# A change to a kernel

A Trainium2 kernel in Tile for eight cores. Each change is traced through the code before it is run; then its result is given, and at the end why.

## The inputs

From the reference program:

~~~python
D_MODEL = 1024
BATCH = 1
SEQ = 1024
DEPTH = 1
CTX_LEN = 256
GRID_W = 64
MIX_WIDTH = D_MODEL
POOL_WIDTH = MIX_WIDTH // 2
POOL_GROUPS = 4
POOL_GROUP_W = POOL_WIDTH // POOL_GROUPS
POOL_WINDOWS = (2, 4, 8, 16)
GLA_WIDTH = MIX_WIDTH - POOL_WIDTH
GLA_HEADS = 4
GLA_DV = GLA_WIDTH // GLA_HEADS
GLA_DK = GLA_DV // 2
GLA_QK = GLA_HEADS * GLA_DK
GATE_RANK = 16
GATE_NORM = 16.0
CHUNK = 32
N_EXPERTS = 16
N_GROUPS = 4
EXPERTS_PER_GROUP = N_EXPERTS // N_GROUPS
TOP_K = 2
D_EXPERT = D_MODEL // 2
MOE_BLOCK = 128
N_MOD = 6
EPS = 1e-6
IN_SPLITS = (POOL_WIDTH, POOL_WIDTH + GLA_QK, POOL_WIDTH + 2 * GLA_QK,
             POOL_WIDTH + 2 * GLA_QK + GLA_WIDTH, POOL_WIDTH + 2 * GLA_QK + 2 * GLA_WIDTH)
IN_WIDTH = IN_SPLITS[-1] + 2 * GATE_RANK
kernel_name = "hybrid_pool_gla_moe_prefix_dit"
_drawn_inputs = setup_float32
def setup_float32(seed: int = 0) -> dict:
    key = jax.random.key(0)
    ks = jax.random.split(key, 22)
    nrm = lambda kk, shape, scale: scale * jax.random.normal(kk, shape, jnp.float32)
    return {
        "x": nrm(ks[0], (BATCH, SEQ, D_MODEL), 1.0),
        "c": nrm(ks[1], (BATCH, D_MODEL), 1.0),
        "ctx": nrm(ks[2], (BATCH, CTX_LEN, D_MODEL), 1.0),
        "c_ctx": nrm(ks[3], (D_MODEL,), 1.0),
        "w_mod": nrm(ks[4], (DEPTH, D_MODEL, N_MOD * D_MODEL), 0.5 * D_MODEL ** -0.5),
        "b_mod": nrm(ks[5], (DEPTH, N_MOD * D_MODEL), 0.02),
        "norm1": 1.0 + nrm(ks[6], (DEPTH, D_MODEL), 0.05),
        "norm2": 1.0 + nrm(ks[7], (DEPTH, D_MODEL), 0.05),
        "w_in": nrm(ks[8], (DEPTH, D_MODEL, IN_WIDTH), D_MODEL ** -0.5),
        "w_gk2": nrm(ks[9], (DEPTH, 2, GATE_RANK, GLA_QK), GATE_RANK ** -0.5),
        "b_gk": nrm(ks[10], (DEPTH, 2, GLA_QK), 0.5),
        "w_pool": nrm(ks[11], (DEPTH, POOL_GROUPS, POOL_GROUP_W, POOL_GROUP_W), POOL_GROUP_W ** -0.5),
        "pool_scale": 1.0 + nrm(ks[12], (DEPTH, POOL_WIDTH), 0.1),
        "gla_gain": 1.0 + nrm(ks[13], (DEPTH, GLA_DV), 0.05),
        "w_out": nrm(ks[14], (DEPTH, MIX_WIDTH, D_MODEL), MIX_WIDTH ** -0.5),
        "w_router": nrm(ks[15], (D_MODEL, N_EXPERTS), D_MODEL ** -0.5),
        "router_bias": nrm(ks[16], (N_EXPERTS,), 0.01),
        "w1": nrm(ks[17], (DEPTH, N_EXPERTS, D_MODEL, D_EXPERT), D_MODEL ** -0.5),
        "w3": nrm(ks[18], (DEPTH, N_EXPERTS, D_MODEL, D_EXPERT), D_MODEL ** -0.5),
        "w2": nrm(ks[19], (DEPTH, N_EXPERTS, D_EXPERT, D_MODEL), D_EXPERT ** -0.5),
        "norm_f": 1.0 + nrm(ks[20], (D_MODEL,), 0.05),
    }
def setup_float32(seed=0):
    import zlib
    import numpy as np
    out = dict(_drawn_inputs(seed))
    spreads = {}
    factors = {'ctx': 4.025, 'c_ctx': 4.714, 'gla_gain': 3.256}
    for name, (base, spread) in spreads.items():
        noise = np.random.default_rng([zlib.crc32(name.encode()), seed]).standard_normal(out[name].shape)
        drawn = base * np.exp(spread * noise) if base else spread * noise
        out[name] = __import__('jax').numpy.asarray(drawn.astype(out[name].dtype))
    for name, factor in factors.items():
        out[name] = (out[name] * factor).astype(out[name].dtype)
    return out
def setup_inputs():
    return {k: jnp.asarray(v).astype(jnp.bfloat16) for k, v in setup_float32(0).items()}
~~~

## The kernel

This version passes the check below. Parts that the changes do not touch are left out, as marked.

~~~python
import numpy as np
import ml_dtypes
from concourse import mybir, bass
from concourse.libnrt import PhysicalAddress, get_dma_mask_from_physical, logical_to_physical_core_id
ALL = ("core_a", "core_b", "hbm")
GRP = [list(range(8))]
BF = mybir.dt.bfloat16
F32 = mybir.dt.float32
OP = mybir.AluOpType
AF = mybir.ActivationFunctionType
AX = mybir.AxisListType
CAP = 40
GROUPS = ((0, 16), (16, 16), (32, 8))
# ... lines 14 to 33 left out
def _tables():
# ... lines 35 to 37 left out
    ident = np.eye(128)
# ... lines 39 to 52 left out
    early = np.concatenate([ident, np.ones((128, 128))], 1)
# ... lines 54 to 68 left out
def kernel(tc, ins, outs):
    nc = tc.nc
    V, A, T, G, S = nc.vector, nc.scalar, nc.tensor, nc.gpsimd, nc.sync
    out = outs[0]
    early_np, late_np, rows_np, cols_np = _tables()
    early_d = nc.inline_tensor(early_np, name="early_tab")
    late_d = nc.inline_tensor(late_np, name="late_tab")
    rows_d = nc.inline_tensor(rows_np, name="rows_tab")
    cols_d = nc.inline_tensor(cols_np, name="cols_tab")
    def bc(ap, shape):
        return ap.to_broadcast(shape)
    def after(load, inst):
        tc.add_manual_dep(load.ins, inst.ins.name,
                          mybir.DependencyInfo(mybir.DependencyClass.Sync, mybir.DependencyReason.DATA),
                          reason="load issue order")
    NS = 2 * CAP
    with tc.sbuf_pool(name="rx", bufs=1) as rx, tc.sbuf_pool(name="sb", bufs=1) as sb, \
            tc.sbuf_pool(name="wk", bufs=1) as wk, tc.psum_pool(name="ps", bufs=8) as ps, tc.manual_schedule():
        def bank(shape, dt=F32, name="bank"):
            return ps.tile(shape, dt, tag="b", name=name)
        def warmup(n):
            w = bank([128, 256], name="wb")
            for _ in range(n):
                T.matmul(w[:], ident, early[:], start=True, stop=True)
        def sload(dst, src, eng=None):
            return (eng or S).dma_start(out=dst, in_=src)
        m1g = rx.tile([128, 8, 32], F32, name="m1g")
        m2g = rx.tile([128, 8, 32], F32, name="m2g")
        kvr = rx.tile([128, 8, 2, 2, 33], BF, name="kvr")
        snr = rx.tile([128, 8, 2, 32], BF, name="snr")
        ug = rx.tile([128, 8, 512], BF, name="ug")
# ... lines 100 to 103 left out
        def preload(func, src=None):
            A.activation(warm[:, 1:2], warm[:, 0:1] if src is None else src, func)
        preload(AF.Tanh)
        cp = sb.tile([2, 128], BF, name="cp")
        sload(cp[0:1, :], ins["c"][:, :])
        sload(cp[1:2, :], ins["c_ctx"][:].rearrange("(o p) -> o p", o=1), A)
        xt = sb.tile([128, 1024], BF, name="xt")
# ... lines 111 to 120 stand in the diff
        sload(vp[0:48, :], ins["b_mod"][0, :].rearrange("(a p) -> a p", p=128), G)
        sload(vp[48:56, :], ins["norm1"][0, :].rearrange("(a p) -> a p", p=128), G)
        sload(vp[56:64, :], ins["norm2"][0, :].rearrange("(a p) -> a p", p=128), G)
        sload(vp[64:68, :], ins["pool_scale"][0, :].rearrange("(a p) -> a p", p=128), G)
        winQK = sb.tile([128, 8, 512], BF, tag="W0", name="winQK")
        def load_win(lo, hi, tag, nm):
            t = winQK[:, :, lo - 512:hi - 512] if tag == "W0" else sb.tile([128, 8, hi - lo], BF, tag=tag, name="win" + nm)
            return t, sload(t[:], ins["w_in"][0, :, lo:hi].rearrange("(k p) f -> p k f", p=128))
        winR, _ = load_win(2048, 2080, "WR", "R")
# ... lines 130 to 134 left out
        winK, _ = load_win(768, 1024, "W0", "K")
        late = sb.tile([128, late_np.shape[1]], BF, name="late")
        KST = late[:, 0:256].rearrange("p (d f) -> p d f", d=2)
        KT = late[:, 256:1280].rearrange("p (d f) -> p d f", d=2)
        QT = late[:, 1280:1536].rearrange("p (d f) -> p d f", d=2)
        MASK = late[:, 1536:1792].rearrange("p (d f) -> p d f", d=2)
        TRI = KST[:, 1, :]
        IOTA = late[:, 1792:1792 + CAP]
        mhalf = sb.tile([128, 4], F32, name="mhalf")
# ... lines 144 to 149 stand in the diff
        for g in range(4):
            V.memset(w4[:, g:g + 1], 4.0 - g)
        gates = {}
        wm2 = sb.tile([128, 4096], BF, tag="wm2", name="wm2")
        rowt = sb.tile([128, 64], BF, name="rowt")
        colt = sb.tile([128, 5, 128], BF, name="colt")
        gainb = sb.tile([128, 128], BF, name="gainb")
        wpool = sb.tile([128, 4, 128], BF, name="wpool")
        wr = sb.tile([128, 8, 16], BF, name="wr")
# ... lines 159 to 182 stand in the diff
            free = list(cc.sems)
            def gather(dst, src_, pat, mode):
                r = free.pop(0)
                inc = cc.remote_dma_broadcast_einops(dst, src_, remote_sem=r, **{mode: pat})
                cc.wait_inc(r, inc, acquire=[dst])
            th0 = wk.tile([2, 128], F32, name="th0")
            A.activation(th0[:], cp[:], AF.Tanh, scale=0.5)
# ... lines 190 to 201 left out
            m1 = sb.tile([128, 32], F32, name="m1")
            m1i = V.tensor_copy(m1[:], pm1[:].rearrange("p a b -> p (a b)"))
            after(gates["m1"], m1i)
            gather(m1g[:], m1[:], "R p f -> S p R f", "repeat")
            def rstd_of(ss, n, width, nm):
                m = wk.tile([128, width], F32, name=nm + "_m")
                V.tensor_scalar(m[:], ss, 1.0 / n, 1e-6, OP.mult, OP.add)
                r = sb.tile([128, width], F32, name=nm)
# ... lines 210 to 217 stand in the diff
            rs1 = rstd_of(ss[:], 1024.0, 2, "rs1")
            xn = sb.tile([128, 1024], BF, tag="xn", name="xn")
            V.tensor_scalar(xn[:], xt[:], rs1[:, 0:1], None, OP.mult)
# ... lines 221 to 231 stand in the diff
            V.tensor_copy(vT[:], pv[:])
            bm, n1T, n2T, psT = vT[:, 0:48], vT[:, 48:56], vT[:, 56:64], vT[:, 64:68]
            pxr = bank([128, 8, 128], BF)
            for k in range(8):
                T.transpose(pxr[:, k, :], xt[:, k * 128:(k + 1) * 128], ident)
            warmup(16)
            m1r = wk.tile([128, 16, 2], F32, name="m1r")
            V.tensor_reduce(m1r[:].rearrange("p a b -> p (a b)"), m1g[:].rearrange("p r f -> p f r"), AX.X, OP.add)
            mA = sb.tile([128, 8, 2], F32, name="mA")
            mB = sb.tile([128, 8, 2], F32, name="mB")
            b1 = bc(bm[:, 0:16].rearrange("p (a o) -> p a o", o=1), [128, 16, 2])
            n1p = wk.tile([128, 8, 2], F32, name="n1p")
            V.scalar_tensor_tensor(n1p[:], b1[:, 8:16, :], 1.0, bc(n1T.rearrange("p (a o) -> p a o", o=1), [128, 8, 2]), OP.add, OP.mult)
# ... lines 245 to 270 stand in the diff
            spc = sb.tile([32, 512], BF, name="spc")
            A.activation(spx[:], plx[:], AF.Softplus, scale=-1.0)
# ... lines 273 to 338 stand in the diff
            V.tensor_copy(kT[:], pqk[:, 2:4, :])
            negi = sb.tile([128, 128], BF, name="negi")
# ... lines 341 to 352 stand in the diff
                pb = bank([128, 256])
# ... lines 354 to 392 stand in the diff
                    pp = bank([128, 2, 128])
                    for pair in range(2):
                        c4 = d * 2 + pair
                        for c in range(4):
                            T.matmul(pp[:, pair, c * 32:c * 32 + 32], kts[c4][64 * par:64 * par + 64, c, :],
                                     qts[c4][64 * par:64 * par + 64, 0, c * 32:c * 32 + 32], start=True, stop=True)
# ... lines 399 to 429 stand in the diff
                    for d in range(2):
                        T.matmul(po[par][:, pair, :], qts[d * 2 + pair][64 * par:64 * par + 64, 1, :],
                                 snr[64 * par:64 * par + 64, pair * 4:pair * 4 + 4, d, :], start=False, stop=(d == 1), skip_group_check=True)
            sso = sb.tile([128, 4], F32, name="sso")
            for par in range(2):
                for pair in range(2):
                    jk = wk.tile([128, 128], BF, name="jk")
# ... lines 437 to 442 stand in the diff
                    h = 2 * pair + par
                    V.scalar_tensor_tensor(gl[:, h, :], po[par][:, pair, :], rso[:, h:h + 1], gate[:, h, :], OP.mult, OP.mult)
            mixP = sb.tile([128, 4, 128], BF, name="mixP")
            mixG = sb.tile([128, 4, 128], BF, name="mixG")
# ... lines 447 to 470 left out
            for e in range(2):
                for i, nm in enumerate(("w1", "w3")):
                    t = sb.tile([128, 8, 512], BF, tag=wtag[2 * e + i], name=f"{nm}s{e}")
                    ld = sload(t[:], ins[nm][0, e, :, :].rearrange("(k p) f -> p k f", p=128))
                    if e == 1:
                        gates.setdefault("x", ld)
                    w13s.append(t)
                t = sb.tile([128, 4, 1024], BF, tag=("wm2", "rowm")[e], name=f"w2s{e}")
# ... lines 479 to 505 stand in the diff
                for dch in range(8):
                    for c in range(4):
                        T.matmul(py[dch // 4][:, dch % 4, :], wouth[dch // 4][:, half * 4 + c, (dch % 4) * 128:(dch % 4 + 1) * 128], mx[:, c, :],
                                 start=(half == 0 and c == 0 and dch % 4 == 0), stop=(half == 1 and c == 3), skip_group_check=True)
            x2T = [wk.tile([128, 4, 128], F32, tag=("f2k", "f2k2")[i], name=f"x2T{i}") for i in range(2)]
            sq = [sb.tile([128, 4, 128], BF, tag="xn", name="sq0"), sb.tile([128, 4, 128], BF, tag="cn", name="sq1")]
            x2b = [sb.tile([128, 4, 128], BF, name=f"x2b{i}") for i in range(2)]
            for hf in range(2):
# ... lines 514 to 520 stand in the diff
                T.matmul(plg[:], x2T[k // 4][:, k % 4, :], wr2[:, k, :], start=(k == 0), stop=(k == 7))
            pss = bank([128, 1])
            for k in range(8):
                T.matmul(pss[:], sq[k // 4][:, k % 4, :], ones[:, 0:1], start=(k == 0), stop=(k == 7))
            rs2 = rstd_of(pss[:], 1024.0, 1, "rs2")
            x2n = [sb.tile([128, 512], BF, name=f"x2n{i}") for i in range(2)]
# ... lines 527 to 538 stand in the diff
            V.tensor_tensor(prs[:, :, 0:3], sbz[:, :, 0:3], sbz[:, :, 1:4], OP.add)
            V.tensor_tensor(prs[:, :, 3:5], sbz[:, :, 0:2], sbz[:, :, 2:4], OP.add)
            V.tensor_tensor(prs[:, :, 5:6], sbz[:, :, 0:1], sbz[:, :, 3:4], OP.add)
            gsc = wk.tile([128, 4], F32, name="gsc")
            V.tensor_reduce(gsc[:], prs[:], AX.X, OP.max)
            gmax = wk.tile([128, 1], F32, name="gmax")
# ... lines 545 to 554 left out
            V.tensor_tensor(v16[:], sbz[:], bc(gm[:], [128, 4, 4]), OP.add)
            m8 = wk.tile([128, 8], F32, name="m8")
            V.max(m8[:], v16[:].rearrange("p a b -> p (a b)"))
            V.tensor_copy(rp[:, 0:2], m8[:, 0:2])
            vr = wk.tile([128, 4, 4], F32, name="vr")
            V.match_replace(vr[:].rearrange("p a b -> p (a b)"), rp[:], v16[:].rearrange("p a b -> p (a b)"), BIG)
# ... lines 561 to 567 stand in the diff
            V.scalar_tensor_tensor(posm[:], ppos[:], 1.0, self_, OP.add, OP.mult)
            P = [sb.tile([128, 8, CAP], BF, tag=f"kt{b}", name=f"P{b}") for b in range(2)]
            for b in range(2):
                V.tensor_tensor(P[b][:], bc(IOTA.rearrange("p (o f) -> p o f", o=1), [128, 8, CAP]),
                                bc(posm[:, b * 8:b * 8 + 8].rearrange("p (e o) -> p e o", o=1), [128, 8, CAP]), OP.is_equal)
            warmup(8)
            xsend = [sb.tile([128, 8, 4 * NS], BF, tag=f"xs{i}", name=f"xsend{i}") for i in range(2)]
            for hf in range(2):
                for kk in range(4):
                    k = hf * 4 + kk
                    for b in range(2):
                        pd = bank([128, 4, NS])
                        T.matmul(pd[:].rearrange("p a b -> p (a b)"), x2n[hf][:, kk * 128:(kk + 1) * 128],
                                 P[b][:].rearrange("p e f -> p (e f)"), start=True, stop=True)
                        dst = xsend[hf][:, b * 4:b * 4 + 4, kk * NS:(kk + 1) * NS]
                        if b == 0:
                            V.tensor_scalar(dst, pd[:], A2[:, k:k + 1], sx2[:, k:k + 1], OP.mult, OP.add)
                        else:
                            xi = A.activation(dst, pd[:], AF.Identity, bias=sx2[:, k:k + 1], scale=A2[:, k:k + 1])
# ... lines 587 to 626 stand in the diff
                for hc in range(4):
                    p1 = bank([128, 8, CAP])
                    p3 = bank([128, 8, CAP])
                    for k in range(8):
                        T.matmul(p1[:], w13s[2 * e][:, k, hc * 128:(hc + 1) * 128], xe[k // 4][:, k % 4, e], start=(k == 0), stop=(k == 7))
                    for k in range(8):
                        T.matmul(p3[:], w13s[2 * e + 1][:, k, hc * 128:(hc + 1) * 128], xe[k // 4][:, k % 4, e], start=(k == 0), stop=(k == 7))
                    s1 = wk.tile([128, 8, CAP], BF, name=f"s1{hc % 2}")
# ... lines 635 to 640 stand in the diff
                        pyy = bank([8 * n, 512])
                        for hc in range(4):
                            T.matmul(pyy[:], hTt[j][:, hc].rearrange("p r a -> p (r a)"), w2s[e][:, hc, hf * 512:(hf + 1) * 512], start=(hc == 0), stop=(hc == 3))
                        V.tensor_tensor(ysend[:, hf * 512:(hf + 1) * 512], pyy[:], gx2b[0:8 * n, hf * 512:(hf + 1) * 512], OP.mult)
                    gather(yrt[e][j][:], ysend[:], "R (S a) f -> S (R a) f", "rearrange")
        with tc.collective(replica_groups=GRP, shared_outs=[og[0][:], og[1][:]], sems=2, stream="fin") as cc:
            p3s = [bank([128, 512], name="p3a"), bank([128, 512], name="p3b")]
            ssf = sb.tile([128, 2], F32, name="ssf")
            pn = [wk.tile([128, 512], F32, tag="f2k", name="pn0"), wk.tile([128, 512], F32, tag="f2k2", name="pn1")]
# ... lines 650 to 667 left out
            for arm in tc.SwitchCoreId([mybir.EngineType.Pool]):
# ... lines 669 to 673 left out
                if rank == 0:
                    cc.wait_entry_barrier(synchronizes=[])
                    n = sum(bin(get_dma_mask_from_physical(phys(q), me)).count("1") for q in range(1, 8))
                    for i in range(2):
                        cc.wait_inc(cc.sems[i], n, acquire=[og[i][:]], expected_ns=1500)
                else:
                    pa = PhysicalAddress.from_phys(phys(0), node_id=arm.node_id_4)
                    for i in range(2):
                        cc.remote_dma(og[i][:, rank, :], ot[i][:], remote_sem=cc.sems[i], pid=pa.pnc, routing_id=pa.rid,
# ... lines 683 to 688 left out
~~~

## The check

Each version is built for the chip and then run in the instruction-level simulator with its race detector on. The run must end, and the outputs must be finite and agree with the reference within bounds. A version can fail by a data race, a semaphore race, a deadlock, NaN or inf, wrong values, a read of memory that it has not written, or a refusal by the build. The simulator fills memory that was never written with NaN and refuses most reads of bytes that still belong to an earlier tile. Tile gives a tile its slot at its first write; tiles of one tag take their slots in the order in which the code first writes them, while other ready work may be reordered; a deadlock over slots is found when the kernel is built.

## Change 1, to the kernel above

~~~diff
--- before.py
+++ after.py
@@ -111,10 +111,10 @@
         sload(xt[:], ins["x"][0, :, :])
         wm1 = sb.tile([128, 2048], BF, tag="wm1", name="wm1")
         sload(wm1[:], ins["w_mod"][0, :, 0:2048])
+        early = sb.tile([128, 256], BF, name="early")
+        sload(early[:], early_d[:, :], A)
         ct = sb.tile([32, 1024], BF, name="ct")
         sload(ct[:], ins["ctx"][0, :, :], A)
-        early = sb.tile([128, 256], BF, name="early")
-        sload(early[:], early_d[:, :], A)
         ident = early[:, 0:128]
         ones = early[:, 128:256]
         vp = sb.tile([68, 128], BF, name="vp")
@@ -144,6 +144,10 @@
         V.memset(mhalf[:], -0.5)
         onesf = sb.tile([128, 128], F32, name="onesf")
         V.memset(onesf[:], 1.0)
+        ss = sb.tile([128, 2], F32, name="ss")
+        V.memset(ss[:], 1.0)
+        rT = sb.tile([33, 160], BF, name="rT")
+        V.memset(rT[32:33, :], 1.0)
         rp = sb.tile([128, 8], F32, name="rp")
         V.memset(rp[:], -BIG)
         w4 = sb.tile([128, 4], F32, name="w4")
@@ -159,24 +163,22 @@
         rbias = sb.tile([128, 16], BF, name="rbias")
         wouth = [sb.tile([128, 8, 512], BF, tag=f"og{i}", name=f"wout{i}") for i in range(2)]
         normfb = sb.tile([128, 1024], BF, name="normfb")
+        pid = S.partition_id()
+        gates["m1"] = sload(rowt[:], rows_d[bass.ds(pid, 1), :, :].rearrange("o p f -> (o p) f"))
+        sload(colt[:], cols_d[:, :].rearrange("p (g f) -> p g f", g=5))
         winV, ld = load_win(1024, 1536, "W1", "V")
-        gates["m1"] = ld
         sload(late[:, 0:256], late_d[:, 0:256])
-        pid = S.partition_id()
-        sload(rowt[:], rows_d[bass.ds(pid, 1), :, :].rearrange("o p f -> (o p) f"))
-        sload(colt[:], cols_d[:, :].rearrange("p (g f) -> p g f", g=5))
         winU, _ = load_win(0, 512, "W2", "U")
         winQ, _ = load_win(512, 768, "W0", "Q")
         sload(late[:, 256:], late_d[:, 256:])
         sload(gainb[:], ins["gla_gain"][0:1, :].to_broadcast([128, 128]))
         sload(rbias[:], ins["router_bias"][:].rearrange("(o e) -> o e", o=1).to_broadcast([128, 16]))
-        winG, gates["kv"] = load_win(1536, 2048, "W3", "G")
+        gates["kv"] = sload(wm2[:], ins["w_mod"][0, :, 2048:6144])
         sload(wpool[:], ins["w_pool"][0, :, :, :].rearrange("g c d -> c g d"))
-        sload(wm2[:], ins["w_mod"][0, :, 2048:6144])
         sload(wr[:], ins["w_router"][:, :].rearrange("(k p) f -> p k f", p=128))
+        winG, gates["m2"] = load_win(1536, 2048, "W3", "G")
         for q in range(4):
-            ld = sload(wouth[q // 2][:, :, (q % 2) * 256:(q % 2 + 1) * 256], ins["w_out"][0, :, q * 256:(q + 1) * 256].rearrange("(k p) f -> p k f", p=128))
-            gates.setdefault("m2", ld)
+            sload(wouth[q // 2][:, :, (q % 2) * 256:(q % 2 + 1) * 256], ins["w_out"][0, :, q * 256:(q + 1) * 256].rearrange("(k p) f -> p k f", p=128))
         with tc.collective(replica_groups=GRP, sems=7 + 2 * NJ,
                            shared_outs=[m1g[:], m2g[:], kvr[:], snr[:], ug[:], xrecv[0][:], xrecv[1][:],
                                         *[y[:] for ys in yrt for y in ys]]) as cc:
@@ -210,8 +212,6 @@
                 G.tensor_tensor(r[:], m[:], mhalf[:, 0:width], OP.pow)
                 return r
             junk = wk.tile([128, 1024], BF, tag="junk", name="junk")
-            ss = sb.tile([128, 2], F32, name="ss")
-            V.memset(ss[:], 1.0)
             A.activation(junk[:], xt[:], AF.Square, accum_out=ss[:, 0:1])
             junk2 = wk.tile([32, 1024], BF, tag="junk2", name="junk2")
             V.scalar_tensor_tensor(junk2[:], ct[:], 1.0, ct[:], OP.mult, OP.mult, accum_out=ss[0:32, 1:2])
@@ -221,11 +221,12 @@
             cn = sb.tile([32, 1024], BF, tag="cn", name="cn")
             V.tensor_scalar(cn[:], ct[:], rs1[0:32, 1:2], None, OP.mult)
             warmup(10)
-            px = [bank([128, 4, 160], BF, name=f"px{i}") for i in range(2)]
+            px = [bank([128, 4, 128], BF, name=f"px{i}") for i in range(2)]
+            pcx = bank([128, 8, 32], BF, name="pcx")
             for k in range(8):
                 T.transpose(px[k % 2][:, k // 2, 0:128], xn[:, k * 128:(k + 1) * 128], ident)
             for k in range(8):
-                T.transpose(px[k % 2][:, k // 2, 128:160], cn[:, k * 128:(k + 1) * 128], ident[0:32, 0:32])
+                T.transpose(pcx[:, k, :], cn[:, k * 128:(k + 1) * 128], ident[0:32, 0:32])
             pv = bank([128, 68], F32)
             T.matmul(pv[:], vp[:], ident[0:68, 0:68], start=True, stop=True)
             vT = sb.tile([128, 68], F32, name="vT")
@@ -245,26 +246,29 @@
             V.tensor_tensor(mA[:], m1r[:, 8:16, :], bc(n1T.rearrange("p (a o) -> p a o", o=1), [128, 8, 2]), OP.mult)
             V.tensor_tensor(mA[:], mA[:], n1p[:], OP.add)
             V.tensor_tensor(mB[:], m1r[:, 0:8, :], b1[:, 0:8, :], OP.add)
-            hTk = []
-            for k in range(8):
-                h = sb.tile([128, 160], BF, name=f"hT{k}")
-                pk_ = px[k % 2][:, k // 2, :]
-                for v, sl in enumerate((slice(0, 128), slice(128, 160))):
-                    if k % 2 == 0:
-                        V.tensor_scalar(h[:, sl], pk_[:, sl], mA[:, k, v:v + 1], mB[:, k, v:v + 1], OP.mult, OP.add)
-                    else:
-                        A.activation(h[:, sl], pk_[:, sl], AF.Identity, bias=mB[:, k, v:v + 1], scale=mA[:, k, v:v + 1])
-                hTk.append(h)
+            hx = []
+            for k in range(8):
+                h = sb.tile([128, 128], BF, name=f"hx{k}")
+                pk_ = px[k % 2][:, k // 2, 0:128]
+                if k % 2 == 0:
+                    V.tensor_scalar(h[:], pk_, mA[:, k, 0:1], mB[:, k, 0:1], OP.mult, OP.add)
+                else:
+                    A.activation(h[:], pk_, AF.Identity, bias=mB[:, k, 0:1], scale=mA[:, k, 0:1])
+                hx.append(h)
+            hcf = wk.tile([128, 8, 32], F32, tag="junk2", name="hcf")
+            V.tensor_tensor(hcf[:], pcx[:], bc(mA[:, :, 1:2], [128, 8, 32]), OP.mult)
+            hc_ = sb.tile([128, 8, 32], BF, name="hc_")
+            V.tensor_tensor(hc_[:], hcf[:], bc(mB[:, :, 1:2], [128, 8, 32]), OP.add)
+            xT = sb.tile([128, 8, 128], BF, name="xT")
             pr = bank([32, 160])
             for k in range(8):
-                T.matmul(pr[:], winR[:, k, :], hTk[k][:], start=(k == 0), stop=(k == 7))
-            rT = sb.tile([33, 160], BF, name="rT")
-            V.memset(rT[32:33, :], 1.0)
-            xT = sb.tile([128, 8, 128], BF, name="xT")
-            V.tensor_copy(rT[0:32, :], pr[:])
-            V.tensor_copy(xT[:], pxr[:])
+                T.matmul(pr[:, 0:128], winR[:, k, :], hx[k][:], start=(k == 0), stop=(k == 7))
+            V.tensor_copy(rT[0:32, 0:128], pr[:, 0:128])
             plx = bank([128, 512])
             T.matmul(plx[:], rT[:, 0:128], w2g[:], start=True, stop=True)
+            for k in range(8):
+                T.matmul(pr[:, 128:160], winR[:, k, :], hc_[:, k, :], start=(k == 0), stop=(k == 7))
+            V.tensor_copy(rT[0:32, 128:160], pr[:, 128:160])
             plc = bank([32, 512])
             T.matmul(plc[:], rT[:, 128:160], w2g[:], start=True, stop=True)
             spx = sb.tile([128, 512], BF, name="spx")
@@ -273,66 +277,78 @@
             A.activation(spc[:], plc[:], AF.Softplus, scale=-1.0)
             preload(AF.Exp, spc[0:1, 0:1])
             rowm = sb.tile([128, 64, 64], BF, tag="rowm", name="rowm")
-            def row_matrices(g):
+            for g in range(4):
                 G.tensor_tensor(rowm[:, g * 16:g * 16 + 16, :], bc(colt[:, 4:5, 0:64], [128, 16, 64]),
                                 bc(rowt[:, g * 16:g * 16 + 16].rearrange("p (a o) -> p a o", o=1), [128, 16, 64]), OP.mult)
-            for g in range(2):
-                row_matrices(g)
-            pkc = bank([32, 256])
+            pkvc = bank([128, 6, 32])
+            for m in range(2):
+                for k in range(8):
+                    T.matmul(pkvc[:, m, :], winQK[:, k, 256 + m * 128:384 + m * 128], hc_[:, k, :], start=(k == 0), stop=(k == 7))
             pkx = bank([128, 256])
             for k in range(8):
-                T.matmul(pkx[:], hTk[k][:, 0:128], winK[:, k, :], start=(k == 0), stop=(k == 7))
-            for k in range(8):
-                T.matmul(pkc[:], hTk[k][:, 128:160], winK[:, k, :], start=(k == 0), stop=(k == 7))
+                T.matmul(pkx[:], hx[k][:], winQK[:, k, 256:512], start=(k == 0), stop=(k == 7))
             kvs = sb.tile([128, 8, 2, 2, 33], BF, name="kvs")
             kvw = kvs[:].rearrange("p (a q) x d c -> p x d a q c", a=2)
+            pe = [bank([n, 2, 256], name=f"pe{n}") for n in (128, 32)]
+            for x_, (sp, n) in enumerate(((spx, 128), (spc, 32))):
+                for d in range(2):
+                    T.matmul(pe[x_][:, d, :], KST[0:n, d, 0:n], sp[:, d * 256:(d + 1) * 256], start=True, stop=True)
             ptot = bank([128, 2, 4])
             for x_, (sp, n) in enumerate(((spx, 128), (spc, 32))):
                 for c4 in range(4):
                     T.matmul(ptot[:, x_, c4:c4 + 1], sp[:, c4 * 128:(c4 + 1) * 128], ones[0:n, 0:1], start=True, stop=True)
-            khs = []
-            for x_, (n, sp, pk_) in enumerate(((128, spx, pkx), (32, spc, pkc))):
-                pe = bank([n, 2, 256])
-                for d in range(2):
-                    T.matmul(pe[:, d, :], KST[0:n, d, 0:n], sp[:, d * 256:(d + 1) * 256], start=True, stop=True)
+            eks = []
+            for x_, n in enumerate((128, 32)):
                 ek = wk.tile([n, 2, 256], BF, tag=("ea0", "ek1")[x_], name=f"ek{x_}")
-                A.activation(ek[:], pe[:], AF.Exp, scale=-1.0 / 16.0)
-                kh = wk.tile([n, 2, 256], BF, tag=("ea1", "kh1")[x_], name=f"kh{x_}")
-                V.tensor_tensor(kh[:], ek[:], bc(pk_[:].rearrange("p (o f) -> p o f", o=1), [n, 2, 256]), OP.mult)
-                khs.append(kh)
+                A.activation(ek[:], pe[x_][:], AF.Exp, scale=-1.0 / 16.0)
+                eks.append(ek)
             for x_ in range(2):
                 A.activation(kvw[:, x_, :, :, :, 32],
                              bc(ptot[:, x_, :].rearrange("p (d a o) -> p d a o", d=2, o=1), [128, 2, 2, 4]), AF.Exp, scale=-1.0 / 16.0)
-            pvx = bank([128, 512])
-            pvc = bank([32, 512])
-            for k in range(8):
-                T.matmul(pvx[:], hTk[k][:, 0:128], winV[:, k, :], start=(k == 0), stop=(k == 7))
-            for k in range(8):
-                T.matmul(pvc[:], hTk[k][:, 128:160], winV[:, k, :], start=(k == 0), stop=(k == 7))
-            vx = sb.tile([128, 512], BF, name="vx")
-            vc = sb.tile([32, 512], BF, name="vc")
-            V.tensor_copy(vx[:], pvx[:])
-            A.copy(vc[:], pvc[:])
-            for x_, vv in enumerate((vx, vc)):
-                pk = bank([128, 4, 128])
-                for c4 in range(4):
-                    d, pair = c4 // 2, c4 % 2
+            khx = wk.tile([128, 2, 256], BF, tag="ea1", name="khx")
+            V.tensor_tensor(khx[:], eks[0][:], bc(pkx[:].rearrange("p (o f) -> p o f", o=1), [128, 2, 256]), OP.mult)
+            for m in range(4):
+                for k in range(8):
+                    T.matmul(pkvc[:, 2 + m, :], winV[:, k, m * 128:m * 128 + 128], hc_[:, k, :], start=(k == 0), stop=(k == 7))
+            kvcT = sb.tile([128, 6, 32], BF, name="kvcT")
+            V.tensor_copy(kvcT[:], pkvc[:])
+            pvx = [bank([128, 256], name=f"pvx{i}") for i in range(2)]
+            vx = [sb.tile([128, 256], BF, name=f"vx{i}") for i in range(2)]
+            for a in range(2):
+                for k in range(8):
+                    T.matmul(pvx[a][:], hx[k][:], winV[:, k, a * 256:(a + 1) * 256], start=(k == 0), stop=(k == 7))
+                if a == 0:
+                    pkt = bank([32, 6, 128], BF)
+                    for m in range(6):
+                        T.transpose(pkt[:, m, :], kvcT[:, m, :], ident)
+                    vc = sb.tile([32, 512], BF, name="vc")
+                    khc = wk.tile([32, 2, 256], BF, tag="kh1", name="khc")
+                    V.tensor_tensor(khc[:], eks[1][:], bc(pkt[:, 0:2, :].rearrange("p (o a) f -> p o (a f)", o=1), [32, 2, 256]), OP.mult)
+                    A.copy(vc[:], pkt[:, 2:6, :].rearrange("p a f -> p (a f)"))
+            V.tensor_copy(vx[0][:], pvx[0][:])
+            A.copy(vx[1][:], pvx[1][:])
+            def vsl(h):
+                return vx[h // 2][:, (h % 2) * 128:(h % 2) * 128 + 128]
+            def state(x_, a):
+                pk = bank([128, 2, 128], name="pk")
+                for d in range(2):
                     for par in range(2):
-                        h = pair * 2 + par
-                        T.matmul(pk[64 * par:64 * par + 64, c4, :], khs[x_][:, d, h * 64:h * 64 + 64], vv[:, h * 128:(h + 1) * 128], start=True, stop=True)
-                dst = kvs[:, :, x_, :, 0:32].rearrange("p s d c -> p d s c")
-                sr = pk[:].rearrange("p (d a) (q c) -> p d (a q) c", d=2, c=32)
-                if x_ == 0:
-                    V.tensor_copy(dst, sr)
-                else:
-                    kvi = A.copy(dst, sr)
+                        h = a * 2 + par
+                        kh_ = (khx, khc)[x_]
+                        T.matmul(pk[64 * par:64 * par + 64, d, :], kh_[:, d, h * 64:h * 64 + 64],
+                                 vsl(h) if x_ == 0 else vc[:, h * 128:(h + 1) * 128], start=True, stop=True)
+                dst = kvs[:, a * 4:a * 4 + 4, x_, :, 0:32].rearrange("p q d c -> p d q c")
+                sr = pk[:].rearrange("p d (q c) -> p d q c", c=32)
+                return V.tensor_copy(dst, sr) if a == 0 else A.copy(dst, sr)
+            for x_, a in ((1, 0), (1, 1), (0, 0), (0, 1)):
+                kvi = state(x_, a)
             after(gates["kv"], kvi)
             gather(kvr[:].rearrange("p r x d c -> p r (x d c)"), kvs[:].rearrange("p r x d c -> p r (x d c)"), "R p S f -> S p R f", "rearrange")
+            V.tensor_copy(xT[:], pxr[:])
             pqk = bank([128, 4, 128])
             for m in range(4):
-                wq = (winQ, winK)[m // 2]
                 for k in range(8):
-                    T.matmul(pqk[:, m, :], wq[:, k, (m % 2) * 128:(m % 2) * 128 + 128], hTk[k][:, 0:128], start=(k == 0), stop=(k == 7))
+                    T.matmul(pqk[:, m, :], winQK[:, k, m * 128:m * 128 + 128], hx[k][:], start=(k == 0), stop=(k == 7))
             qT = sb.tile([128, 2, 128], BF, name="qT")
             kT = sb.tile([128, 2, 128], BF, name="kT")
             A.activation(qT[:], pqk[:, 0:2, :], AF.Copy, scale=0.125)
@@ -341,12 +357,10 @@
             V.tensor_scalar(negi[:], ident, -1.0, None, OP.mult)
             pu = bank([128, 512])
             for k in range(8):
-                T.matmul(pu[:], hTk[k][:, 0:128], winU[:, k, :], start=(k == 0), stop=(k == 7))
+                T.matmul(pu[:], hx[k][:], winU[:, k, :], start=(k == 0), stop=(k == 7))
             u = sb.tile([128, 512], BF, name="u")
             A.copy(u[:], pu[:])
-            row_matrices(2)
-            row_matrices(3)
-            kts, qts = [], []
+            kts, qts, eas = [], [], []
             for c4 in range(4):
                 d, pair = c4 // 2, c4 % 2
                 pa = bank([128, 512])
@@ -354,39 +368,50 @@
                 T.matmul(pa[:], spx[:, c4 * 128:(c4 + 1) * 128], KT[:, d, :], start=True, stop=True)
                 T.matmul(pb[:, 0:128], spx[:, c4 * 128:(c4 + 1) * 128], QT[:, d, :], start=True, stop=True)
                 T.matmul(pb[:, 128:256], spx[:, c4 * 128:(c4 + 1) * 128], MASK[:, d, :], start=True, stop=True)
-                ea = wk.tile([128, 4, 128], BF, name=f"ea{c4 % 2}")
-                eb = wk.tile([128, 2, 128], BF, name=f"eb{c4 % 2}")
+                ea = wk.tile([128, 4, 128], BF, name=f"ea{c4}")
+                eb = wk.tile([128, 2, 128], BF, name=f"eb{c4}")
                 A.activation(ea[:], pa[:].rearrange("p (c f) -> p c f", c=4), AF.Exp, scale=-1.0 / 16.0)
                 A.activation(eb[:], pb[:].rearrange("p (c f) -> p c f", c=2), AF.Exp, scale=-1.0 / 16.0)
+                eas.append((ea, eb))
+            af = sb.tile([128, 8, 4], F32, name="af")
+            V.tensor_copy(af[:], kvr[:].rearrange("p r x d c -> p r (x d) c")[:, :, :, 32])
+            sst_ = [[sb.tile([128, 32], F32, name=f"st{d}{i}") for i in range(2)] for d in range(2)]
+            sns = sb.tile([128, 8, 2, 32], BF, name="sns")
+            sf = sb.tile([128, 2, 8, 32], F32, name="sf")
+            gtmp = sb.tile([128, 32], F32, name="gtmp")
+            def chain_step(d, o, p_, a_, kv_):
+                if d == 0:
+                    V.scalar_tensor_tensor(o, p_, a_, kv_, OP.mult, OP.add)
+                else:
+                    G.tensor_tensor(gtmp[:], p_, bc(a_, [128, 32]), OP.mult)
+                    G.tensor_tensor(o, gtmp[:], kv_, OP.add)
+            order = [list(range(8)), list(range(7, -1, -1))]
+            prev = [kvr[:, order[d][0], 1, d, 0:32] for d in range(2)]
+            for i in range(1, 8):
+                for d in range(2):
+                    n = order[d][i]
+                    o = sst_[d][i % 2][:] if i < 7 else sf[:, d, order[d][0], :]
+                    chain_step(d, o, prev[d], af[:, n, 2 + d:3 + d], kvr[:, n, 1, d, 0:32])
+                    prev[d] = o
+            for i in range(7):
+                for d in range(2):
+                    n = order[d][i]
+                    o = sf[:, d, order[d][i + 1], :]
+                    chain_step(d, o, prev[d], af[:, n, d:d + 1], kvr[:, n, 0, d, 0:32])
+                    prev[d] = o
+            A.copy(sns[:, :, 0, :], sf[:, 0])
+            V.tensor_copy(sns[:, :, 1, :], sf[:, 1])
+            gather(snr[:].rearrange("p r d c -> p r (d c)"), sns[:].rearrange("p r d c -> p r (d c)"), "R p S f -> S p R f", "rearrange")
+            gather(ug[:], u[:], "R p f -> S p R f", "repeat")
+            for c4 in range(4):
+                pair = c4 % 2
+                ea, eb = eas[c4]
                 kt = sb.tile([128, 4, 128], BF, name=f"kt{c4}")
                 qt = sb.tile([128, 2, 128], BF, name=f"qt{c4}")
                 V.tensor_tensor(kt[:], ea[:], bc(kT[:, pair:pair + 1, :], [128, 4, 128]), OP.mult)
                 V.tensor_tensor(qt[:], eb[:], bc(qT[:, pair:pair + 1, :], [128, 2, 128]), OP.mult)
                 kts.append(kt)
                 qts.append(qt)
-            af = sb.tile([128, 8, 4], F32, name="af")
-            V.tensor_copy(af[:], kvr[:].rearrange("p r x d c -> p r (x d) c")[:, :, :, 32])
-            sst_ = [[sb.tile([128, 32], F32, name=f"st{d}{i}") for i in range(2)] for d in range(2)]
-            sns = sb.tile([128, 8, 2, 32], BF, name="sns")
-            sf = sb.tile([128, 2, 8, 32], F32, name="sf")
-            order = [list(range(8)), list(range(7, -1, -1))]
-            prev = [kvr[:, order[d][0], 1, d, 0:32] for d in range(2)]
-            for i in range(1, 8):
-                for d in range(2):
-                    n = order[d][i]
-                    o = sst_[d][i % 2][:] if i < 7 else sf[:, d, order[d][0], :]
-                    V.scalar_tensor_tensor(o, prev[d], af[:, n, 2 + d:3 + d], kvr[:, n, 1, d, 0:32], OP.mult, OP.add)
-                    prev[d] = o
-            for i in range(7):
-                for d in range(2):
-                    n = order[d][i]
-                    o = sf[:, d, order[d][i + 1], :]
-                    V.scalar_tensor_tensor(o, prev[d], af[:, n, d:d + 1], kvr[:, n, 0, d, 0:32], OP.mult, OP.add)
-                    prev[d] = o
-            A.copy(sns[:, :, 0, :], sf[:, 0])
-            V.tensor_copy(sns[:, :, 1, :], sf[:, 1])
-            gather(snr[:].rearrange("p r d c -> p r (d c)"), sns[:].rearrange("p r d c -> p r (d c)"), "R p S f -> S p R f", "rearrange")
-            gather(ug[:], u[:], "R p f -> S p R f", "repeat")
             sTs = {}
             for d in range(2):
                 for par in range(2):
@@ -399,31 +424,18 @@
                     sT = sb.tile([128, 2, 128], BF, name=f"sT{d}{par}")
                     V.tensor_tensor(sT[:], pp[:], bc(MASK[:, d:d + 1, :], [128, 2, 128]), OP.mult)
                     sTs[d, par] = sT
-            pg = bank([128, 512])
-            for k in range(8):
-                T.matmul(pg[:], hTk[k][:, 0:128], winG[:, k, :], start=(k == 0), stop=(k == 7))
-            w13s = []
-            wtag = ("W0", "W1", "W2", "W3")
-            thg = wk.tile([128, 512], F32, tag="f2k", name="thg")
-            A.activation(thg[:], pg[:], AF.Tanh, scale=0.5)
-            sg = wk.tile([128, 512], F32, tag="f2k2", name="sg")
-            V.scalar_tensor_tensor(sg[:], thg[:], 1.0, pg[:], OP.add, OP.mult)
-            gate = sb.tile([128, 4, 128], BF, name="gate")
-            V.scalar_tensor_tensor(gate[:], sg[:].rearrange("p (h f) -> p h f", h=4), 0.5,
-                                   bc(gainb[:].rearrange("p (o f) -> p o f", o=1), [128, 4, 128]), OP.mult, OP.mult)
             pm2 = bank([128, 32])
             for c in range(32):
                 T.matmul(pm2[:, c:c + 1], wm2[:, c * 128:(c + 1) * 128], cT[:, 0:1], start=True, stop=True)
             m2 = sb.tile([128, 32], F32, name="m2")
             after(gates["m2"], V.tensor_copy(m2[:], pm2[:]))
             gather(m2g[:], m2[:], "R p f -> S p R f", "repeat")
-            warmup(8)
             po = [bank([128, 2, 128], name="po0"), bank([128, 2, 128], name="po1")]
             for par in range(2):
                 for pair in range(2):
                     h = pair * 2 + par
                     for d in range(2):
-                        T.matmul(po[par][:, pair, :], sTs[d, par][:, pair, :], vx[:, h * 128:(h + 1) * 128],
+                        T.matmul(po[par][:, pair, :], sTs[d, par][:, pair, :], vsl(h),
                                  start=(d == 0 and pair == 0), stop=False, skip_group_check=True)
             for par in range(2):
                 for pair in range(2):
@@ -437,6 +449,47 @@
                     acc = sso[:, 2 * pair + par:2 * pair + par + 1]
                     A.activation(jk[:], po[par][:, pair, :], AF.Square, accum_out=acc)
             rso = rstd_of(sso[:], 128.0, 4, "rso")
+            m2v = sb.tile([128, 32], F32, name="m2v")
+            V.tensor_reduce(m2v[:], m2g[:].rearrange("p r f -> p f r"), AX.X, OP.add)
+            V.tensor_tensor(m2v[:], m2v[:], bm[:, 16:48], OP.add)
+            gx1, sx2, gx2 = m2v[:, 0:8], m2v[:, 8:16], m2v[:, 24:32]
+            A2 = sb.tile([128, 8], F32, name="A2")
+            V.scalar_tensor_tensor(A2[:], m2v[:, 16:24], 1.0, n2T, OP.add, OP.mult)
+            wrf = sb.tile([128, 8, 16], F32, name="wrf")
+            V.tensor_copy(wrf[:], wr[:])
+            wr2 = sb.tile([128, 8, 16], F32, name="wr2")
+            V.tensor_tensor(wr2[:], wrf[:], bc(A2[:].rearrange("p (k o) -> p k o", o=1), [128, 8, 16]), OP.mult)
+            plb = bank([1, 16])
+            for k in range(8):
+                T.matmul(plb[:], sx2[:, k:k + 1], wrf[:, k, :], start=(k == 0), stop=(k == 7))
+            lbr = sb.tile([1, 16], F32, name="lbr")
+            V.tensor_copy(lbr[:], plb[:])
+            plbb = bank([128, 16])
+            T.matmul(plbb[:], onesf[0:1, :], lbr[:], start=True, stop=True)
+            lb = sb.tile([128, 16], F32, name="lb")
+            V.tensor_copy(lb[:], plbb[:])
+            rb5 = sb.tile([128, 4, 4], F32, name="rb5")
+            V.tensor_scalar(rb5[:].rearrange("p a b -> p (a b)"), rbias[:], 0.5, None, OP.add)
+            gx2b = sb.tile([128, 1024], F32, tag="wm1", name="gx2b")
+            for hf in range(2):
+                pgb = bank([128, 512])
+                for k in range(4):
+                    gd = wk.tile([128, 128], F32, name=f"gd{k % 2}")
+                    V.tensor_scalar(gd[:], ident, gx2[:, hf * 4 + k:hf * 4 + k + 1], None, OP.mult)
+                    T.matmul(pgb[:, k * 128:(k + 1) * 128], onesf[:], gd[:], start=True, stop=True)
+                A.copy(gx2b[:, hf * 512:(hf + 1) * 512], pgb[:])
+            pg = bank([128, 512])
+            for k in range(8):
+                T.matmul(pg[:], hx[k][:], winG[:, k, :], start=(k == 0), stop=(k == 7))
+            w13s = []
+            wtag = ("W0", "W1", "W2", "W3")
+            thg = wk.tile([128, 512], F32, tag="f2k", name="thg")
+            A.activation(thg[:], pg[:], AF.Tanh, scale=0.5)
+            sg = wk.tile([128, 512], F32, tag="f2k2", name="sg")
+            V.scalar_tensor_tensor(sg[:], thg[:], 1.0, pg[:], OP.add, OP.mult)
+            gate = sb.tile([128, 4, 128], BF, name="gate")
+            V.scalar_tensor_tensor(gate[:], sg[:].rearrange("p (h f) -> p h f", h=4), 0.5,
+                                   bc(gainb[:].rearrange("p (o f) -> p o f", o=1), [128, 4, 128]), OP.mult, OP.mult)
             gl = sb.tile([128, 4, 128], BF, name="gl")
             for par in range(2):
                 for pair in range(2):
@@ -479,27 +532,6 @@
                 sload(t[:], ins["w2"][0, e, :, :].rearrange("(k p) f -> p k f", p=128))
                 w2s.append(t)
             sload(normfb[:], ins["norm_f"][:].rearrange("(o e) -> o e", o=1).to_broadcast([128, 1024]))
-            m2v = sb.tile([128, 32], F32, name="m2v")
-            V.tensor_reduce(m2v[:], m2g[:].rearrange("p r f -> p f r"), AX.X, OP.add)
-            V.tensor_tensor(m2v[:], m2v[:], bm[:, 16:48], OP.add)
-            gx1, sx2, gx2 = m2v[:, 0:8], m2v[:, 8:16], m2v[:, 24:32]
-            A2 = sb.tile([128, 8], F32, name="A2")
-            V.scalar_tensor_tensor(A2[:], m2v[:, 16:24], 1.0, n2T, OP.add, OP.mult)
-            wrf = sb.tile([128, 8, 16], F32, name="wrf")
-            V.tensor_copy(wrf[:], wr[:])
-            wr2 = sb.tile([128, 8, 16], F32, name="wr2")
-            V.tensor_tensor(wr2[:], wrf[:], bc(A2[:].rearrange("p (k o) -> p k o", o=1), [128, 8, 16]), OP.mult)
-            plb = bank([1, 16])
-            for k in range(8):
-                T.matmul(plb[:], sx2[:, k:k + 1], wrf[:, k, :], start=(k == 0), stop=(k == 7))
-            lbr = sb.tile([1, 16], F32, name="lbr")
-            V.tensor_copy(lbr[:], plb[:])
-            plbb = bank([128, 16])
-            T.matmul(plbb[:], onesf[0:1, :], lbr[:], start=True, stop=True)
-            lb = sb.tile([128, 16], F32, name="lb")
-            V.tensor_copy(lb[:], plbb[:])
-            rb5 = sb.tile([128, 4, 4], F32, name="rb5")
-            V.tensor_scalar(rb5[:].rearrange("p a b -> p (a b)"), rbias[:], 0.5, None, OP.add)
             py = [bank([128, 4, 128], name="py0"), bank([128, 4, 128], name="py1")]
             for half in range(2):
                 mx = (mixP, mixG)[half]
@@ -514,7 +546,9 @@
                 for kk in range(4):
                     dch = hf * 4 + kk
                     V.scalar_tensor_tensor(x2T[hf][:, kk, :], py[hf][:, kk, :], gx1[:, dch:dch + 1], xT[:, dch, :], OP.mult, OP.add)
-                A.activation(sq[hf][:], x2T[hf][:], AF.Square)
+                for q in range(2):
+                    A.activation(sq[hf][:, 2 * q:2 * q + 2, :], x2T[hf][:, 2 * q:2 * q + 2, :], AF.Square)
+            for hf in range(2):
                 A.copy(x2b[hf][:], x2T[hf][:])
             plg = bank([128, 16])
             for k in range(8):
@@ -527,12 +561,12 @@
             pxt = [bank([128, 512], BF, name=f"pxt{i}") for i in range(2)]
             for k in range(8):
                 T.transpose(pxt[k // 4][:, (k % 4) * 128:(k % 4 + 1) * 128], x2b[k // 4][:, k % 4, :], ident)
-            for hf in range(2):
-                A.activation(x2n[hf][:], pxt[hf][:], AF.Copy, scale=rs2[:, 0:1])
             z = wk.tile([128, 16], F32, name="z")
             V.scalar_tensor_tensor(z[:], plg[:], rs2[:, 0:1], lb[:], OP.mult, OP.add)
             s0 = wk.tile([128, 4, 4], F32, name="s0")
             A.activation(s0[:].rearrange("p a b -> p (a b)"), z[:], AF.Tanh, scale=0.5)
+            for hf in range(2):
+                A.activation(x2n[hf][:], pxt[hf][:], AF.Copy, scale=rs2[:, 0:1])
             sbz = sb.tile([128, 4, 4], F32, name="sbz")
             V.scalar_tensor_tensor(sbz[:], s0[:], 0.5, rb5[:], OP.mult, OP.add)
             prs = wk.tile([128, 4, 6], F32, name="prs")
@@ -561,7 +595,7 @@
             sel = sb.tile([128, 4, 4], BF, name="sel")
             V.scalar_tensor_tensor(sel[:], vr[:], 0.5 * BIG, bc(gs[:], [128, 4, 4]), OP.is_gt, OP.mult)
             self_ = sel[:].rearrange("p a b -> p (a b)")
-            warmup(24)
+            warmup(20)
             ppos = bank([128, 16])
             T.matmul(ppos[:], TRI, self_, start=True, stop=True)
             posm = sb.tile([128, 16], BF, name="posm")
@@ -587,40 +621,10 @@
                 if hf == 1:
                     after(gates["x"], xi)
                 gather(xrecv[hf][:], xsend[hf][:], "R p S f -> S p R f", "rearrange")
-            gx2b = sb.tile([128, 1024], F32, name="gx2b")
-            for hf in range(2):
-                pgb = bank([128, 512])
-                for k in range(4):
-                    gd = wk.tile([128, 128], F32, name=f"gd{k % 2}")
-                    V.tensor_scalar(gd[:], ident, gx2[:, hf * 4 + k:hf * 4 + k + 1], None, OP.mult)
-                    T.matmul(pgb[:, k * 128:(k + 1) * 128], onesf[:], gd[:], start=True, stop=True)
-                A.copy(gx2b[:, hf * 512:(hf + 1) * 512], pgb[:])
-            s1_ = wk.tile([128, 16], F32, name="s1_")
-            V.tensor_scalar(s1_[:], s0[:].rearrange("p a b -> p (a b)"), 0.5, 0.5, OP.mult, OP.add)
-            wsel = sb.tile([128, 16], F32, name="wsel")
-            V.tensor_tensor(wsel[:], s1_[:], self_, OP.mult)
-            wsum = wk.tile([128, 1], F32, name="wsum")
-            V.tensor_reduce(wsum[:], wsel[:], AX.X, OP.add)
-            wrec = wk.tile([128, 1], F32, name="wrec")
-            V.reciprocal(wrec[:], wsum[:])
-            wn = sb.tile([128, 16], BF, name="wn")
-            V.tensor_scalar(wn[:], wsel[:], wrec[:, 0:1], None, OP.mult)
-            PT = []
-            for e in range(2):
-                for j, (c0, n) in enumerate(GROUPS):
-                    pw = sb.tile([128, 8, n], BF, name=f"Pw{e}{j}")
-                    for b in range(2):
-                        V.tensor_tensor(pw[:, b * 4:b * 4 + 4, :], P[b][:].rearrange("p (r e) c -> p e r c", e=2)[:, e, :, c0:c0 + n],
-                                        bc(wn[:].rearrange("p (r e a) -> p e r a", e=2, a=1)[:, e, b * 4:b * 4 + 4, :], [128, 4, n]), OP.mult)
-                    ppt = bank([8 * n, 128], BF)
-                    T.transpose(ppt[:], pw[:].rearrange("p r a -> p (r a)"), ident)
-                    t = sb.tile([8 * n, 128], BF, name=f"PT{e}{j}")
-                    A.copy(t[:], ppt[:])
-                    PT.append(t)
-            warmup(16)
+            warmup(12)
             og = [sb.tile([128, 8, 512], BF, tag=f"og{i}", name=f"og{i}") for i in range(2)]
             for i in range(2):
-                V.memset(og[i][:], 0.0)
+                G.memset(og[i][:], 0.0)
             for e in range(2):
                 xe = [xrecv[hf][:].rearrange("p r (k e c) -> p k e r c", k=4, e=2) for hf in range(2)]
                 hTt = [sb.tile([128, 4, 8, n], BF, name=f"hTt{e}{c0}") for c0, n in GROUPS]
@@ -635,6 +639,29 @@
                     A.activation(s1[:], p1[:], AF.Silu)
                     for j, (c0, n) in enumerate(GROUPS):
                         V.tensor_tensor(hTt[j][:, hc], s1[:, :, c0:c0 + n], p3[:, :, c0:c0 + n], OP.mult)
+                if e == 0:
+                    s1_ = wk.tile([128, 16], F32, name="s1_")
+                    V.tensor_scalar(s1_[:], s0[:].rearrange("p a b -> p (a b)"), 0.5, 0.5, OP.mult, OP.add)
+                    wsel = sb.tile([128, 16], F32, name="wsel")
+                    V.tensor_tensor(wsel[:], s1_[:], self_, OP.mult)
+                    wsum = wk.tile([128, 1], F32, name="wsum")
+                    V.tensor_reduce(wsum[:], wsel[:], AX.X, OP.add)
+                    wrec = wk.tile([128, 1], F32, name="wrec")
+                    V.reciprocal(wrec[:], wsum[:])
+                    wn = sb.tile([128, 16], BF, name="wn")
+                    V.tensor_scalar(wn[:], wsel[:], wrec[:, 0:1], None, OP.mult)
+                    PT = []
+                    for e in range(2):
+                        for j, (c0, n) in enumerate(GROUPS):
+                            pw = sb.tile([128, 8, n], BF, name=f"Pw{e}{j}")
+                            for b in range(2):
+                                V.tensor_tensor(pw[:, b * 4:b * 4 + 4, :], P[b][:].rearrange("p (r e) c -> p e r c", e=2)[:, e, :, c0:c0 + n],
+                                                bc(wn[:].rearrange("p (r e a) -> p e r a", e=2, a=1)[:, e, b * 4:b * 4 + 4, :], [128, 4, n]), OP.mult)
+                            ppt = bank([8 * n, 128], BF)
+                            T.transpose(ppt[:], pw[:].rearrange("p r a -> p (r a)"), ident)
+                            t = sb.tile([8 * n, 128], BF, name=f"PT{e}{j}")
+                            A.copy(t[:], ppt[:])
+                            PT.append(t)
                 for j, (c0, n) in enumerate(GROUPS):
                     ysend = sb.tile([8 * n, 1024], BF, tag=f"ys{j}", name=f"ysend{e}{j}")
                     for hf in range(2):
~~~

### Trace

1. The hunks, in order.
 - Load order: `early` goes before `ct`; `rowt` and `colt` go ahead of `winV`; `wm2` goes ahead of `winG`. `gates` m1, kv and m2 now name the `rowt`, `wm2` and `winG` loads.
 - `ss` and `rT` are allocated and memset early.
 - Context transposes go to a new bank `pcx`; `hTk` becomes `hx`, `hcf` (tag junk2) and `hc_`; `pr` is filled in two column groups.
 - `pkvc`, `kvcT`, `pkt`, `khx`, `khc` and `state` replace the K/V code; the `xT` copy moves later.
 - The reverse state chain goes to `G` with `gtmp`; `ea`/`eb` get four names each.
 - `pg`, the `m2v` block and `gx2b` (tag wm1) move; `sq` is split; `z`/`s0` go ahead of `x2n`; warmups shrink.
 - `og` memsets go to `G`; the `wn`/`PT` block moves under `if e == 0` inside the expert loop.

2. Loads and gates. Does any gate make a load wait for an instruction that itself needs that load or one issued behind it? `after(gates["m1"], m1i)` makes the `rowt` load, an early load into a tile with no earlier owner, wait for `m1i`. The kv gate is `wm2`, a first use of tag wm2. The m2 gate is `winG`, a first use of W3. None of the three instructions needs the load that its gate holds or one issued behind it, so no cycle forms. The later weight loads into W0..W3, wm2 and rowm come after `pg` and `pm2`, the last readers, in the code.

3. `rT`. `V.memset(rT[32:33, :], 1.0)` supplies the bias row. `V.tensor_copy(rT[0:32, 0:128], ...)` precedes `plx`, and the copy of 128:160 precedes `plc`. Every row and column is written before its read.

4. `pr` holds two groups in one bank. The Trainium skill's PSUM page says `first_mm` clears only bits, over the bank and the quadrants written. The first group is complete at k=7 before the second starts, and its data stay. Tile serializes the V read of columns 0:128 against the T write of 128:160, a same-bank pair. No collision and no lost sum. `pkvc` likewise runs its six groups one after another: m=0 and 1, then 2 to 5, none open at once.

5. Context shapes. `pcx` is 8*32*2 = 512 bytes; `pkt` is 6*128*2 = 1536 bytes; `pe128` is 2*256*4 = 2048 bytes, one bank exactly. `T.transpose(pkt[:, m, :], kvcT[:, m, :], ident)` turns [128,32] into [32,128]. Blocks 0:2 give K as 256 columns and 2:6 give V as 512, matching `khc` and `vc`.

6. Could the eight bank slots deadlock, as `pxr` is now held until after the kv gather? At `pvx0` the holders are at most `pxr`, `pkvc`, `pkx`, `pe128`, `pe32`, `ptot` and `pvx0`, seven. `pkt` is the eighth at worst, and its matmul inputs need `kvcT`, whose copy frees `pkvc`. The Exp reads free `pe` and `ptot`, and none waits for `pvx1`. The second `pvx` is first written after `pkt`, by which time slots are free. This closes.

7. The `G` chain. `gtmp`, `af`, `kvr`, `sst_` and `sf` are SBUF, so GpSimd may touch them. At i=1, d=1, n=6: `gtmp` = prev*af, then o = gtmp + kv. At i=7, o is `sf[:, 1, 7, :]`; the second loop i=0 writes `sf[:, 1, 6, :]` and i=6 writes index 0. All eight are written. Same-engine hazards on `gtmp` go through Tile's tracking.

8. Tag reuse. `khx` on ea1 is last read in `state` before `ea1` is written at c4=1. `hcf` needs 1024 bytes against `junk2`'s 2048. `gx2b` needs 4096 bytes, the size of `wm1`, whose load is for the first modulation product. `m2v`, `A2`, `gx1` and `lb` now come before their first readers; `m2g` is gathered above them.

9. `G.memset(og[i][:], 0.0)` is an SBUF write, legal on GpSimd. Tag og{i} still holds `wout` until the py matmuls finish, and those lie earlier.

10. The moved block. The outer loop is `for e in range(2):`; inside, under `if e == 0:`, stands another `for e in range(2):`. Does the outer name survive? Python has one function scope here, and the inner loop assigns the same `e`. After it ends, `e` is 1. The list comprehensions have their own scope, but this is a plain for.

11. Trip one by hand. `e` = 0: `xe` and `hTt` come from expert 0, with `w13s[0]` and `w13s[1]`. The block runs, `PT` gets 6 entries, `e` = 1. Next, `for j, (c0, n) in enumerate(GROUPS)` resets j, c0, n but not e. The matmul uses `w2s[e]` = `w2s[1]` on expert 0's hidden values, and `gather(yrt[e][j][:], ...)` sends to `yrt[1][0]`, `yrt[1][1]`, `yrt[1][2]`.

12. Trip two. The iterator sets `e` = 1 and the `if` is skipped. `w2s[1]` is right, and the three gathers again target `yrt[1][0..2]`. Six semaphores are popped, the same count as intended. No gather names `yrt[0][0..2]`, and the `acquire=[dst]` waits cover only `yrt[1]`.

13. Who else writes `yrt[0]`? It is listed in `shared_outs`, which names it but sends no data. Its allocation is in left-out lines, as is the combine that reads it. The six `PT` tiles for both experts and the six-element `yrt` indicate a combine over both, so the `yrt[0]` bytes reach it unwritten.

14. A second effect: each rank sends twice to the same bytes of every peer's `yrt[1][j]`, on two semaphores. The shared ys{j} slot holds back the second `ysend` until the first is read, but the Trainium skill's DMA page says a finished read does not mean a landed write. A race over these bytes is therefore possible, depending on what the send's completion covers.

15. Ranking. The step-10 rebinding happens in every build, so the missing writes to `yrt[0]` are certain, while the double write is only possibly unordered. Wrong w2 for expert 0 is masked by the overwrite. The forecast is a failure by reading receive tiles nobody filled; NaN from those bytes, or a race report on `yrt[1]`, are the next likeliest forms.

Verdict before the run: it reads memory that it has not written, or goes out of bounds (chance of passing: 3 in 100).

### Result

The version read memory that it had not written, or went out of bounds.

~~~text
concourse.bass_interp.WorkerFailure: Worker process crashed during simulation: 1 (exit code 1), 2 (exit code 1), 3 (exit code 1), 4 (exit code 1), 5 (exit code 1), 6 (exit code 1), 7 (exit code 1), 8 (exit code 1)
Worker 1 raised RuntimeError: Attempt to read data for sbuf tensor yrecv00_115 (id: 13) accessed memory that's uninitialized
(The other workers' errors are in this exception's `raised`, and on stderr.)
~~~

## Trying a fix

Steps 10 to 13 found this fault. `yrecv00` in the message is likely the tile `yrt[0][0]`: the inner `for e in range(2):` leaves `e` at 1, so no gather names `yrt[0]`. A repair has to keep the outer `e`; renaming the inner variable does so and leaves the block where the change put it.

~~~diff
--- before.py
+++ after.py
@@ -652,13 +652,13 @@
                     V.tensor_scalar(wn[:], wsel[:], wrec[:, 0:1], None, OP.mult)
                     PT = []
-                    for e in range(2):
+                    for e_ in range(2):
                         for j, (c0, n) in enumerate(GROUPS):
-                            pw = sb.tile([128, 8, n], BF, name=f"Pw{e}{j}")
+                            pw = sb.tile([128, 8, n], BF, name=f"Pw{e_}{j}")
                             for b in range(2):
-                                V.tensor_tensor(pw[:, b * 4:b * 4 + 4, :], P[b][:].rearrange("p (r e) c -> p e r c", e=2)[:, e, :, c0:c0 + n],
-                                                bc(wn[:].rearrange("p (r e a) -> p e r a", e=2, a=1)[:, e, b * 4:b * 4 + 4, :], [128, 4, n]), OP.mult)
+                                V.tensor_tensor(pw[:, b * 4:b * 4 + 4, :], P[b][:].rearrange("p (r e) c -> p e r c", e=2)[:, e_, :, c0:c0 + n],
+                                                bc(wn[:].rearrange("p (r e a) -> p e r a", e=2, a=1)[:, e_, b * 4:b * 4 + 4, :], [128, 4, n]), OP.mult)
                             ppt = bank([8 * n, 128], BF)
                             T.transpose(ppt[:], pw[:].rearrange("p r a -> p (r a)"), ident)
-                            t = sb.tile([8 * n, 128], BF, name=f"PT{e}{j}")
+                            t = sb.tile([8 * n, 128], BF, name=f"PT{e_}{j}")
                             A.copy(t[:], ppt[:])
                             PT.append(t)
~~~

With `e_` inside the block, trip one uses `w2s[0]` and its three gathers fill `yrt[0][0..2]`; trip two fills `yrt[1]`, so each receive tile is named once and the double write of step 14 goes too. Tile shapes and the semaphore count stay. The remaining risk is a second fault in the large reordering that this crash hid, such as a race or values outside the bounds; the traced steps found none. Chance of passing: 85 in 100.

The patched version passed the check.

The run confirms the rename: the read of `yrecv00_115` no longer fails and nothing further shows. Outside the block the rename alters only `w2s[e]`, `yrt[e][j]` and the name of `ysend`, so the unfilled tensor was one of `yrt[0][0..2]`; that it is `yrt[0][0]` is read from its name, as its allocation is left out. The patch cures the fault and gives up no part of the change. Moving the block back ahead of the outer loop would mend it too, but undo that move. The patched version was not run on a chip.

## Why change 1 failed

A Python `for` rebinds its name in the whole function, and an outer loop sets its own variable again only at the start of its next trip. Before the change the inner loop stood ahead of the outer one, whose iterator then set `e` itself, so it did no harm. A chip would be harmed too: by the code no result reaches `yrt[0]`, whatever old bytes it holds (not run).

The trace in hindsight. The forecast was right. Step 10 decided it, by asking whether the outer `e` survives the inner loop; steps 11 and 12 carried that to three untouched tiles.

Step 2 is false where it calls `pg` and `pm2` "the last readers" of all those tags: they read W3 and wm2, while W0, W1 and W2 are last read by the `pqk`, `pvx` and `pu` matmuls, which come earlier; no printed line reads `rowm`, so its last reader is not shown.

Step 11 is false in a detail: `xe` is a view that holds both experts, and only its index `e` in the `p1` and `p3` matmuls picks expert 0. Step 15's "masked by the overwrite" is a guess, since step 14 leaves the landing order open. Step 13 rests on left-out lines for the combine; the message settles only that a tensor with the name `yrecv00_115` is read. The double write of step 14 is not settled by the runs; the patched version lacks it, as each `yrt[e][j]` is gathered into once.

To carry over. When a block with its own loop is moved inside another Python loop, check whether it rebinds the outer loop variable, and trace which buffers the later lines of that trip then name.
